# A change to a kernel

A Trainium2 kernel in raw Bass. Each change is traced through the code before it is run; then its result is given, and at the end why.

## The inputs

From the reference program:

~~~python
D_MODEL = 2048
BATCH = 1
SEQ = 512
DEPTH = 1
CHUNK = 64
D_MIX = D_MODEL
ATTN_WIDTH = D_MIX // 2
SSD_WIDTH = D_MIX - ATTN_WIDTH
ATTN_HEAD_DIM = 128
ATTN_Q_HEADS = ATTN_WIDTH // ATTN_HEAD_DIM
ATTN_KV_HEADS = 2
ROPE_THETA = 500000.0
ROPE_PARTIAL_DIV = 4
IDX_HEADS = 16
IDX_HEAD_DIM = 64
IDX_TOPK_MAX = 256
Q_BLOCK = 128
SSD_HEAD_DIM = 64
SSD_HEADS = SSD_WIDTH // SSD_HEAD_DIM
SSD_GROUPS = 4
SSD_HEADS_PER_GROUP = SSD_HEADS // SSD_GROUPS
SSD_STATE = 128
SSD_CONV = 4
SSD_CHUNK = CHUNK
SSD_XBC_WIDTH = SSD_WIDTH + 2 * SSD_GROUPS * SSD_STATE
DEEPNORM_ALPHA = (2.0 * DEPTH) ** 0.25
DEEPNORM_BETA = (8.0 * DEPTH) ** -0.25
LN_EPS = 1e-5
RMS_EPS = 1e-5
IN_WIDTHS = (
    ATTN_Q_HEADS * ATTN_HEAD_DIM,
    ATTN_KV_HEADS * ATTN_HEAD_DIM,
    ATTN_KV_HEADS * ATTN_HEAD_DIM,
    ATTN_WIDTH,
    IDX_HEADS * IDX_HEAD_DIM,
    IDX_HEAD_DIM,
    IDX_HEADS,
    SSD_WIDTH,
    SSD_XBC_WIDTH,
    SSD_HEADS,
)
IN_TOTAL = sum(IN_WIDTHS)
VALUE_COL = 2
def setup_inputs(seed=0):
    out = dict(first_inputs(seed))
    for name, value in second_inputs(seed + 1).items():
        if name != "x":
            out[name + "_2"] = value
    return out
def setup_inputs(seed=0):
    import zlib
    import numpy as np
    out = dict(_drawn_inputs(seed))
    spreads = {}
    factors = {'conv_b': 7.585,
     'ln_b': 3.834,
     'norm1_g_2': 5.291,
     'gm_norm_g_2': 8.0,
     'gm_bs_2': 4.269,
     'q_norm_g_2': 8.0,
     'k_norm_g_2': 8.0,
     'out_norm_g_2': 6.091,
     'norm2_g_2': 4.954,
     'b_group_2': 8.0,
     'b_route_2': 8.0}
    for name, (base, spread) in spreads.items():
        noise = np.random.default_rng([zlib.crc32(name.encode()), seed]).standard_normal(out[name].shape)
        drawn = base * np.exp(spread * noise) if base else spread * noise
        out[name] = __import__('jax').numpy.asarray(drawn.astype(out[name].dtype))
    for name, factor in factors.items():
        out[name] = (out[name] * factor).astype(out[name].dtype)
    return out
~~~

## The kernel

This version passes the check below. Parts that the changes do not touch are left out, as marked.

~~~python
import concourse.bass as bass
from concourse import mybir
from contextlib import ExitStack
import numpy as np
F32 = mybir.dt.float32
I32 = mybir.dt.int32
ALU = mybir.AluOpType
ACT = mybir.ActivationFunctionType
AX = mybir.AxisListType
P = 128
S = 512
D = 2048
TT = S // P
KD = D // P
# ... lines 15 to 30 left out
C_Q, C_K, C_ZA, C_QI, C_KI, C_Z, C_XBC, C_DT = 0, 1024, 1536, 2560, 3584, 3664, 4688, 6736
def host_constants():
# ... lines 33 to 35 left out
    def rope(rot, theta=500000.0):
        half = rot // 2
# ... lines 38 to 64 left out
    at, cols, out = 0, {}, []
    for name, a in parts.items():
        a = np.ascontiguousarray(a).astype(np.float32)
        cols[name] = (at, at + a.shape[1])
# ... lines 69 to 72 left out
class Steps:
    def __init__(self, eng, own):
        self.eng, self.own, self.n, self.last, self.counts = eng, own, 0, None, {}
    def do(self, ins, sem=None, value=None):
        if sem is None:
            self.n += 1
            ins.then_inc(self.own, 1)
            self.last = (self.own, self.n)
        else:
            if value is None:
                value = self.counts[sem.name] = self.counts.get(sem.name, 0) + 1
            ins.then_inc(sem, 1)
            self.last = (sem, value)
    def settle(self):
        self.eng.wait_ge(*self.last)
def program(nc, a, out):
    ctx = ExitStack()
    with ctx:
# ... lines 91 to 93 left out
        def sem(name):
            if name not in sems:
                sems[name] = ctx.enter_context(nc.semaphore(name))
            return sems[name]
        RX = sb("RX", [P, 8192])
        RH = sb("RH", [P, 8192])
        RM = sb("RM", [P, 8192])
        RW = sb("RW", [P, 8192])
        RA = sb("RA", [P, 10240])
        RG = sb("RG", [P, 6144])
# ... lines 104 to 108 left out
        H = RH[:, :].rearrange("p (t d) -> p t d", t=TT)
        Hx = RH[:, :].rearrange("p (t k q) -> p t k q", t=TT, k=KD)
        M = RM[:, :].rearrange("p (k t) -> p k t", k=KD)
        W = RW[:, :].rearrange("p (s k n) -> p s k n", s=4, k=8)
# ... lines 113 to 119 left out
        SL = RA[:, 2048:4096].rearrange("p (s t) -> p s t", s=4)
        CV = RA[:, 4096:5120].rearrange("p (s t) -> p s t", s=2)
        RAWS = [RA[:, b:b + 2048].rearrange("p (s t) -> p s t", s=4) for b in (5120, 7168)]
        sums_x = [RM[:, 2048 * n:2048 * n + 2048].rearrange("p (k t) -> p k t", k=8) for n in range(4)]
        sums_late = sums_x[0:2] + [RG[:, b:b + 2048].rearrange("p (k t) -> p k t", k=8) for b in (2048, 4096)]
# ... lines 125 to 130 stand in the diff
        xdd = RA[:, 4096:6144].rearrange("p (s e) -> p s e", s=2)
        Hst = RA[:, 6144:7168]
        Dm = RA[:, 7168:8192].rearrange("p (s r l) -> p s r l", s=2, r=SR)
# ... lines 134 to 139 left out
        kiT = sb("kiT", [P, S])[:, :]
        V = RA[:, 1536:2560].rearrange("p (t e) -> p t e", t=TT)
# ... lines 142 to 162 left out
        yT = RM[:, 0:4096].rearrange("p (k t) -> p k t", k=8)
# ... lines 164 to 169 left out
        gate = RG[:, 4096:6144]
# ... lines 171 to 188 left out
        XP = RM[:, 4096:8192].rearrange("p (k t) -> p k t", k=8)
# ... lines 190 to 237 left out
        br = sb("br", [P, 36])
# ... lines 239 to 290 left out
        chunks = [("xbc", w_in, C_XBC + 512 * i, 512, 16, False) for i in range(4)]
        chunks += [("small", w_in, None, 96, 16, True)]
        chunks += [("z", w_in, C_Z + 512 * i, 512, 16, True) for i in range(2)]
        chunks += [("qi", w_in, C_QI + 512 * i, 512, 16, True) for i in range(2)]
        chunks += [("q", w_in, C_Q + 512 * i, 512, 16, True) for i in range(2)]
        chunks += [("kv", w_in, C_K, 512, 16, True)]
        chunks += [("za", w_in, C_ZA + 512 * i, 512, 16, False) for i in range(2)]
        chunks += [("out", w_out, 512 * i, 512, 16, True) for i in range(4)]
        chunks += [(k, w_in2, c, 512, 16, True) for k, c in (("q2", 1024), ("k2", 1536), ("v2", 2048), ("va", 512), ("ua", 0))]
        chunks += [("out2", w_out2, 512 * i, 512, 8, True) for i in range(4)]
        first = {}
        for n, ch in enumerate(chunks):
# ... lines 303 to 314 stand in the diff
            if c in FAST or len(order) == len({h for h, _ in order}):
                return order
            return [(h, n if slots[2 * h] < slots[2 * h + 1] else 1 - n) for h, n in order]
        loads, load_of, release_of = [], {}, {}
        landed = [0, 0, 0, 0]
        slots_in_turn = [0, 1, 2, 3]
        for c, ch in enumerate(chunks):
            for q in loading(c, slots_in_turn[len(loads):len(loads) + len(quarters(c))]):
                s = slots_in_turn[len(loads)]
                landed[s] += 32 if ch[0] in ("small", "out2") else 16
                load_of[c, q] = (s, landed[s])
                loads.append((c, q))
# ... lines 327 to 336 stand in the diff
            tokens, h = int(name[1]) - 1, int(name[2]) - 1
            at = 8 * (1 - h) if c in FAST_OUT else 8 * h
            return act[:, at:at + 8, 256 * tokens:256 * tokens + 256]
        def z_part(c, tokens, columns):
            at = 4 * (c - Z_AT) + 2 * columns
            return Zk[:, 2 * tokens:2 * tokens + 2, at:at + 2, :]
        def both_quarters(c, h, k):
# ... lines 344 to 349 stand in the diff
            use[key] = (b, times[b])
            times[b] += 1
# ... lines 352 to 355 left out
        def posts(c):
            kind = chunks[c][0]
# ... lines 358 to 383 left out
        IX_AT = first["q"]
# ... lines 385 to 400 left out
        KV_AT = att_step(3)
        SB_AT = first["va"]
# ... lines 403 to 409 stand in the diff
        for kt in range(KD):
            plan_aux(("xT", kt))
# ... lines 412 to 504 left out
                plan("slots0", 5)
                plan("slots", 6)
# ... lines 507 to 514 stand in the diff
        def filled(eng, key):
            b, n = use[key]
            eng.wait_ge(bank_full[b], n + 1)
            return ps[b]
        def freed(key):
            b, n = use[key]
            return bank_free[b], n + 1
# ... lines 522 to 553 left out
        def _(sp):
# ... lines 555 to 591 left out
            for c, q in loads:
                kind, w, col, width, kk, _ = chunks[c]
                h, half = q
# ... lines 595 to 601 left out
                if kind == "small":
                    sp.dma_start(W[:, s, :, 0:80], rows[:, 8 * h:8 * h + 8, C_KI:C_KI + 80]).then_inc(w_landed[s], 16)
                    sp.dma_start(W[:, s, :, 80:96], rows[:, 8 * h:8 * h + 8, C_DT:C_DT + 16]).then_inc(w_landed[s], 16)
                elif kind == "out2":
                    for part in range(2):
                        at = 4 * (1 - part)
                        sp.dma_start(W[:, s, 4 * part:4 * part + 4, :], rows[:, at:at + 4, col + 256 * half:col + 256 * half + 256]).then_inc(w_landed[s], 16)
                else:
                    at = 8 * (1 - h) if kind == "out" else 8 * h
                    sp.dma_start(W[:, s, :, :], rows[:, at:at + 8, col + 256 * half:col + 256 * half + 256]).then_inc(w_landed[s], 16)
# ... lines 612 to 620 left out
                if n == 1:
                    sp.dma_start(H[:, :, 512:1024], x_rows[:, :, 512:1024]).then_inc(sem("x_part"), 16)
                if n == 2:
                    sp.dma_start(H[:, :, 1024:D], x_rows[:, :, 1024:D]).then_inc(x_landed, 16)
# ... lines 625 to 627 left out
                if n == 4:
                    for dst, src in SMALL[1:]:
                        sp.dma_start(dst, src).then_inc(small_landed, 16)
# ... lines 631 to 680 left out
        def _(pool):
# ... lines 682 to 714 left out
            for h in range(2):
                part = slice(1024 * h, 1024 * h + 1024)
                pool.dma_start(WR[:, 8 * h:8 * h + 8, 0:4], a["w_group_2"][0, part].rearrange("(q j) n -> q j n", j=8)).then_inc(sem("router_landed"), 16)
                pool.dma_start(WR[:, 8 * h:8 * h + 8, 4:36], a["w_route_2"][0, part].rearrange("(q j) n -> q j n", j=8)).then_inc(sem("router_landed"), 16)
            xn2_rows = xn2_d.rearrange("t (h d) -> (t h) d", h=2)
            out_rows = out[0].rearrange("t (h d) -> (t h) d", h=2)
            def gather(w, index):
                pool.indirect_dma_start(out=xg[w], out_offset=None, in_=xn2_rows, in_offset=bass.IndirectOffsetOnAxis(ap=index, axis=0),
                                        bounds_check=2 * S - 1, oob_is_err=False).then_inc(sem(f"xg_landed{w}"), 16)
            def scatter(w, index):
                pool.indirect_dma_start(out=out_rows, out_offset=bass.IndirectOffsetOnAxis(ap=index, axis=0), in_=yb[w], in_offset=None,
                                        bounds_check=2 * S - 1, oob_is_err=False, compute_op=ALU.add).then_inc(sem(f"y_added{w}"), 16)
# ... lines 727 to 765 left out
        def _(pe):
# ... lines 767 to 774 left out
            last = [None]
# ... lines 776 to 860 left out
            def beside(c, kt):
# ... lines 862 to 885 left out
                for k in TURN_ROWS_AT.get((c, kt), ()):
                    pe.wait_ge(sem("part_ready"), 8)
# ... lines 888 to 923 left out
            def project(c):
# ... lines 925 to 927 left out
                for kt in range(kk):
# ... lines 929 to 932 left out
                    if c == first["out2"]:
                        pe.wait_ge(*freed(("yT", kt)))
# ... lines 935 to 939 left out
                    for j in range(4):
# ... lines 941 to 958 left out
                        if kt == kk - 1:
                            full(ins, key)
                            if j == 3:
                                pe.wait_ge(*last[0])
                                pe.sem_inc(slot_free, 1 if kind == "small" else 2)
                    beside(c, kt)
            def project_first():
                banks = [claim(("P", 0, j)) for j in range(4)]
                for q in quarters(0):
# ... lines 968 to 984 left out
                    if h == 1:
                        pe.wait_ge(*last[0])
                        pe.sem_inc(slot_free, 1)
            def project_seven(c):
                token_major = chunks[c][5]
                kt = 0
                for n, (name, factor, q, _) in enumerate(SEVEN):
# ... lines 992 to 994 left out
                    if factor[0] == "S":
                        pe.wait_ge(sem("left_sums"), left_sums(c, factor))
                    if name in ("M1", "M2", "M3"):
                        s, count = load_of[c, q]
# ... lines 999 to 1017 stand in the diff
                act = {"out": M, "out2": yT}.get(chunks[c][0], X)
                kk = chunks[c][4]
                for j in range(4):
# ... lines 1021 to 1024 left out
                    for q in quarters(c):
                        h, n = q
                        if j == 0:
                            s, count = load_of[c, q]
# ... lines 1029 to 1037 left out
                    if j == 3:
                        pe.wait_ge(*last[0])
                        pe.sem_inc(slot_free, 1)
# ... lines 1041 to 1050 left out
            def turn_rows(tt):
                pe.wait_ge(sem("part_ready"), 13 + tt)
                for q in range(2):
                    transposes(("hS", tt, q), [Hh[:, tt, 1, 4 * q + j, :] for j in range(4)])
            def route_first():
                bk = claim("LT")
                pe.wait_ge(sem("router_folded"), 1)
                for k in range(8):
                    pe.wait_ge(*freed(("hR", k)))
# ... lines 1060 to 1062 left out
            def route_rows(tt):
# ... lines 1064 to 1066 left out
                for j in range(8):
                    lo = 64 * (j % 2)
                    ins = nc.tensor.matmul(bk[lo:lo + 36, tt * P:(tt + 1) * P], WR[:, 8 + j, :], XS[tt % 2][:, j, :], start=False, stop=tt == 3 and j >= 6,
                                           skip_group_check=True)
# ... lines 1071 to 1085 left out
            def post(c):
                kind = chunks[c][0]
                i = c - first[kind]
                for key in posts(c):
                    j = key[2]
                    if kind == "xbc":
                        pe.wait_ge(sem("silu_done"), 4 * i + j + 1)
                        src = SL[:, j, :] if i < 2 else bfm[:, j, :]
# ... lines 1094 to 1157 left out
            nc.tensor.matmul(bk[:, 0:P], C["before"], EM.rearrange("p t e -> p (t e)"), start=True, stop=False, skip_group_check=True)
# ... lines 1159 to 1248 left out
        def _(act):
# ... lines 1250 to 1252 left out
            act.dma_start(H[:, :, 0:512], x_rows[:, :, 0:512]).then_inc(sem("ident_landed"), 16)
# ... lines 1254 to 1261 left out
            def take_product(c, name, dst, func, done=None):
                key = ("P", c, name)
                src = pair(filled(act, key))
                if chunks[c][0] == "z":
                    src = src.rearrange("p t (k e) -> p t k e", k=2)
                fn(dst, src, func, *freed(key))
                if done is not None:
                    act.wait_ge(*freed(key))
                    act.sem_inc(done, 1)
# ... lines 1271 to 1274 left out
            def take_post(c):
                kind = chunks[c][0]
                i = c - first[kind]
                for key in posts(c):
                    j = key[2]
                    bk = filled(act, key)
                    if kind == "xbc":
                        src = bk[:, :].rearrange("p (t e) -> p t e", t=TT)
# ... lines 1283 to 1292 left out
            def work(c):
                kind = chunks[c][0]
                i = c - first[kind]
                for j in range(4):
# ... lines 1297 to 1320 left out
                    elif kind in ("q2", "k2"):
                        if c not in FAST:
                            fn(T2[:, j, :], filled(act, key)[:, :], ACT.Copy, *freed(key))
                        if j == 3:
                            for tt in range(TT):
                                for name in (("M2", "M3") if tt < 2 else ("M4",)) if c in FAST else (tt,):
                                    act.wait_ge(*freed(("P", c, name)))
                                fn(SQ[:, tt, :], T2[:, tt, :], ACT.Square)
                    elif kind == "out2":
# ... lines 1330 to 1336 stand in the diff
                if kind in ("q2", "k2"):
                    act.wait_ge(sem("mean_ready"), ("q2", "k2").index(kind) + 1)
                    fn(rs[:, 0:16], rs[:, 0:16], ACT.Sqrt, sem("root_ready"))
            def square_part(i, j):
                act.wait_ge(sem("part_ready"), 4 * i + j + 1)
                fn(junk, H[:, j, i * 512:(i + 1) * 512], ACT.Square, accum_out=ss[:, 4 * j + i:4 * j + i + 1])
                st.settle()
                act.sem_inc(sem("part_squared"), 1)
# ... lines 1345 to 1362 left out
            def last_rows():
# ... lines 1364 to 1378 left out
                fn(LTs[0:36, :], filled(act, "LT")[0:36, :], ACT.Copy, sem("logits_taken"))
                act.wait_ge(sem("row_scaled"), 1)
                store_row(3)
                for u in range(2):
                    fn(xg[u], C["ones"][:, 0:1].to_broadcast([P, 1024]), ACT.Copy, sem("xg_zero"), scale=0.0)
                for tt in range(TT):
                    act.dma_start(out[0, tt * P:(tt + 1) * P, :], H[:, tt, :]).then_inc(sem("out_stored"), 16)
            def index_relu(part):
                for m in part:
# ... lines 1388 to 1390 left out
                        act.wait_ge(sem("relu_used"), m - len(R) + 1)
                    nk = (i + 1) * P
# ... lines 1393 to 1398 stand in the diff
                    d12, d22 = V[:, 0:2, :], V[:, 2:4, :]
                elif kind == "out":
                    d12, d22 = out_parts[0:2]
                elif kind == "k2":
# ... lines 1403 to 1410 stand in the diff
                    if kind == "k2":
                        act.wait_ge(*freed(("hT", 3, 0)))
                    if kind == "v2" or c - 1 in FAST and kind in ("qi", "q") and chunks[c - 1][0] in ("qi", "q"):
                        act.wait_ge(*freed(("P", c - 1, "M4")))
                    take_product(c, "M1", d12, ACT.Copy)
                if kt == 4:
                    take_product(c, "M5", d22, ACT.Copy)
                if kt == 10 and kind == "z":
                    take_product(c, "M2", z_part(c, 0, 0), ACT.Silu, sem("z_ready"))
                elif kt == 10 and kind in ("k2", "v2"):
                    take_product(c, "M2", (T2 if kind == "k2" else V2)[:, 0:2, 0:256], ACT.Copy)
                elif kt == 10 and kind != "out":
# ... lines 1423 to 1428 left out
                    act.wait_ge(*freed(("P", c, "M2")))
                    act.sem_inc(sem("copied"), 1)
# ... lines 1431 to 1440 left out
            def squares(i):
# ... lines 1442 to 1445 left out
                act.sem_inc(sem("ms_summed"), 1)
# ... lines 1447 to 1480 left out
            def exps(u):
# ... lines 1482 to 1488 left out
                act.sem_inc(sem("exp_done"), 1)
            def load_rows():
                for tt in range(TT):
                    act.dma_start(H[:, tt, :], a["x"][0, tt * P:(tt + 1) * P, :]).then_inc(x_landed, 16)
# ... lines 1493 to 1497 left out
            def weigh(h):
                if h:
                    filled(act, ("O", h - 1))
                for j, made in ((0, 1), (1, 3), (3, 3), (2, 4)):
                    act.wait_ge(sem("log_a_ready"), 4 * h + made)
                    bk = ps[use["Z", h, (0, 1, 2, 1)[j]][0]]
                    src = bk[:, 384:512] if j == 3 else bk[:, 0:S - P * j]
                    fn(tri(ATall, j), src, ACT.Exp, *(freed(("Z", h, (0, 1, 2, 1)[j])) if j != 1 else (None, None)))
                act.wait_ge(*freed(("Z", h, 2)))
                act.sem_inc(sem("a_ready"), 1)
# ... lines 1508 to 1521 left out
            def gated2():
# ... lines 1523 to 1526 left out
                for half in range(2):
                    act.dma_start(gate2[64 * half:64 * half + 64, :], gates_d[1, 1024 * half:1024 * half + 1024].partition_broadcast(64)).then_inc(sem("gate2_landed"), 16)
            def stage(n):
                for c in STAGES[n]:
# ... lines 1531 to 1548 left out
                    if c == SB_AT + 1:
# ... lines 1550 to 1554 left out
                        act.dma_start(gate, bcast_row(gates_d[0])).then_inc(sem("gate_landed"), 16)
# ... lines 1556 to 1568 left out
                    for kt in range(KD):
# ... lines 1570 to 1587 left out
                        if (c, kt) == TURN_QI_AT:
                            take_post(c - 1)
                            st.settle()
                            act.sem_inc(sem("index_turned"), 1)
# ... lines 1592 to 1614 left out
            def standard_row(tt):
# ... lines 1616 to 1618 left out
                fn(H[:, tt, :], H[:, tt, :], ACT.Identity, sem("standard_row"), scale=rs[:, tt:tt + 1], bias=mv[:, tt, 0:1])
            def square_row(tt):
# ... lines 1621 to 1624 left out
                fn(XR[tt], H[:, tt, :], ACT.Square, sem("squares_done"), accum_out=ss[:, tt:tt + 1])
            def normal_row(tt):
# ... lines 1627 to 1629 left out
                fn(XR[tt], H[:, tt, :], ACT.Copy, sem("xn_tile"), scale=ss[:, 8 + tt:9 + tt])
# ... lines 1631 to 1681 left out
        def _(dve):
            v = nc.vector
            st = Steps(dve, sem("dve_done"))
            def tt_(dst, x, y, op, s=None, n=None):
                st.do(v.tensor_tensor(dst, x, y, op), s, n)
# ... lines 1687 to 1696 left out
            def mod_steps(n):
                for _ in range(n):
# ... lines 1699 to 1709 left out
                    if kt == KD - 1:
                        st.settle()
                        dve.sem_inc(mod_ready, 1)
# ... lines 1713 to 1732 left out
            def time_steps():
# ... lines 1734 to 1740 left out
                stt(dtA[:, :, :], dt_[:, :, :], -1.0, ea[:, :].unsqueeze(1).to_broadcast([P, TT, 16]), ALU.mult, ALU.mult, s=sem("dtA_ready"))
# ... lines 1742 to 1747 left out
            def index_sums(part):
                for m in part:
# ... lines 1750 to 1758 left out
                    else:
                        dve.wait_ge(sem("relu_used"), IX.index((hd - 1, i)) + 1)
# ... lines 1761 to 1809 left out
            def product(c, name):
                return pair(filled(dve, ("P", c, name)))
            def sum_left(c):
                A = {x: left(c, x) for x in ("A11", "A12", "A21", "A22", "S1", "S2", "S3", "S4")}
                tt_(A["S1"], A["A21"], A["A22"], ALU.add, sem("left_sums"))
                dve.wait_ge(*st.last)
                tt_(A["S2"], A["S1"], A["A11"], ALU.subtract, sem("left_sums"))
                dve.wait_ge(*st.last)
                sum_left_rest(c)
# ... lines 1819 to 1826 left out
            def other_sums(c):
                s, count = load_of[c, (1, 1)]
                dve.wait_ge(w_landed[s], count)
                filled(dve, ("P", c, "M5"))
                dve.wait_ge(sem("right_sums"), 3 * FAST.index(c) + 1)
                b11, b12, b21, b22 = (quarter(c, q) for q in ((0, 0), (0, 1), (1, 0), (1, 1)))
                tt_(b12, b22, b12, ALU.subtract, sem("right_sums"))
                dve.wait_ge(sem("right_sums"), 3 * FAST.index(c) + 2)
                tt_(b11, b12, b11, ALU.subtract)
                filled(dve, ("P", c, "M2"))
                tt_(b21, b21, b12, ALU.subtract)
                st.settle()
                dve.sem_inc(sem("right_sums"), 1)
            def parts(c):
# ... lines 1841 to 1849 left out
                if kind == "k2":
                    d12, d22, d21 = key_parts
                    return [d12, d21, d22] + [T2[:, 2 * t:2 * t + 2, 256 * n:256 * n + 256] for t, n in ((0, 1), (1, 0), (1, 1))]
                d12, d22 = T_PARTS[c >= IX_AT]
                return [d12, T[:, 2:4, 0:256], d22, T[:, 0:2, 256:512], T[:, 2:4, 0:256], T[:, 2:4, 256:512]]
            def combine(c, kt):
                d12, d21, d22, r12, r21, r22 = parts(c)
# ... lines 1857 to 1859 left out
                if kt == 11:
                    dve.wait_ge(*freed(("P", c, "M1")))
                    tt_(d12, d12, ended("M6"), ALU.add, *freed(("P", c, "M6")))
                if kt == 13:
                    dve.wait_ge(*freed(("P", c, "M6")))
# ... lines 1865 to 1871 left out
                    dve.wait_ge(*freed(("P", c, "M7")))
                    dve.wait_ge(*freed(("P", c, "M5")))
# ... lines 1874 to 1876 left out
            def combine_out(c, kt):
# ... lines 1878 to 1881 left out
                d12, d22, d21 = out_parts
                if kt == 8:
                    stt(h(0, 0), h(0, 0), ALPHA, product(c, "M2"), ALU.mult, ALU.add, *freed(("P", c, "M2")))
                if kt == 11:
                    dve.wait_ge(*freed(("P", c, "M1")))
                    tt_(d12, d12, product(c, "M6"), ALU.add, *freed(("P", c, "M6")))
                    dve.wait_ge(*freed(("P", c, "M6")))
                    stt(h(0, 1), h(0, 1), ALPHA, d12, ALU.mult, ALU.add)
                if kt == 13:
# ... lines 1891 to 1893 left out
                    dve.wait_ge(*freed(("P", c, "M7")))
                    dve.wait_ge(*freed(("P", c, "M5")))
                    tt_(d22, d22, d21, ALU.add)
                    stt(h(1, 0), h(1, 0), ALPHA, d21, ALU.mult, ALU.add)
                    st.settle()
                    stt(h(1, 1), h(1, 1), ALPHA, d22, ALU.mult, ALU.add)
                if kt == KD:
                    st.settle()
                    tt_(h(1, 0), h(1, 0), product(c, "M4"), ALU.add, *freed(("P", c, "M4")))
                    for name in ("M2", "M3", "M4"):
# ... lines 1904 to 1909 stand in the diff
                    part = H[:, tt, 1536:2048]
                    stt(part, part, ALPHA, filled(dve, key)[:, :], ALU.mult, ALU.add, *freed(key))
                    dve.wait_ge(*st.last)
                    st.do(v.bn_stats(bst[:, tt, 3, :], part))
# ... lines 1914 to 1966 left out
            def work(c):
                kind = chunks[c][0]
                i = c - first[kind]
                if kind == "xbc":
                    for j in range(4):
# ... lines 1972 to 1987 left out
                        dve.sem_inc(sem("conv_done"), 1)
                elif kind == "small":
# ... lines 1990 to 1996 left out
                    dve.sem_inc(sem("ki_ready"), 1)
                elif kind in ("q", "kv", "qi"):
                    dve.wait_ge(sem("copied"), c - first["qi"] + 2)
                    dve.wait_ge(*freed(("P", c, "M3")))
                    dve.wait_ge(*freed(("P", c, "M4")))
# ... lines 2002 to 2008 left out
                    dve.sem_inc(sem("rope_ready"), 1)
                elif kind == "out":
                    if i == 0:
                        dve.wait_ge(x_landed, 16 + 16 * TT)
                    for tt in range(TT):
                        key = ("P", c, tt)
                        part = H[:, tt, i * 512:(i + 1) * 512]
# ... lines 2016 to 2018 left out
                elif kind in ("q2", "k2"):
                    n = ("q2", "k2").index(kind)
# ... lines 2021 to 2026 left out
                    x = T2[:, :, :].rearrange("p t (h d) -> p (t h) d", d=P)
                    tt_(x, x, per(rs[:, 0:16], [P, 16, P]), ALU.mult, sem("norm_ready"))
# ... lines 2029 to 2041 stand in the diff
                tt_(gtmp, filled(dve, key)[:, :], gate[:, cols], ALU.mult, *freed(key))
                dve.wait_ge(*freed(key))
                part = H[:, tt, cols]
                tt_(part, part, gtmp, ALU.add, sem("part_ready"))
                st.settle()
            def fold_router():
                dve.wait_ge(sem("router_landed"), 64)
                stt(G2[:, :], MV[:, 4, :], 1.0, n2g[:, :], ALU.add, ALU.mult)
                tt_(WRsh, WR, per(MV[:, 3, :], [P, KD, 36]), ALU.mult)
# ... lines 2051 to 2057 stand in the diff
                if tt >= 2:
                    dve.wait_ge(sem("rows_routed"), tt - 1)
                st.do(v.tensor_copy(XS[tt % 2][:, 4:8, :], bk[:, :].rearrange("p (j t) -> p j t", j=4)), *freed(key))
# ... lines 2061 to 2065 left out
            def last_rows(c):
# ... lines 2067 to 2079 left out
                ts(XNs[3], H[:, 3, :], rs[:, 19:20], None, ALU.mult, s=sem("row_scaled"))
# ... lines 2081 to 2083 left out
            def clamp(i):
# ... lines 2085 to 2089 left out
                dve.sem_inc(sem("clamped"), 1)
            def middle(i):
# ... lines 2092 to 2097 left out
                dve.sem_inc(sem("decay_ready"), 1)
            def back(i):
                c, g = divmod(i, SG)
                cols = slice(g * 256, (g + 1) * 256)
# ... lines 2102 to 2112 left out
                if i < 12:
# ... lines 2114 to 2123 left out
                    dve.sem_inc(sem("state_ready"), 1)
            def gate_rows():
# ... lines 2126 to 2132 left out
                for c in range(TT):
                    z = Zk[:, c].rearrange("p (g k) e -> p g k e", k=2)
                    tt_(z, z, rs[:, 4 * c:4 * c + 4].unsqueeze(2).unsqueeze(3).to_broadcast([P, 4, 2, P]), ALU.mult, sem("gated_ready"))
# ... lines 2136 to 2178 left out
            def negative_abs(h):
# ... lines 2180 to 2187 left out
                dve.sem_inc(sem("abs_ready"), 1)
            def softplus(h):
# ... lines 2190 to 2192 left out
                for j in range(4):
                    part = tri(SPall, j)[:, 0:P]
                    tt_(part, part, C["before"], ALU.mult)
                st.settle()
                dve.sem_inc(sem("fail_ready"), 1)
# ... lines 2198 to 2219 left out
            def va_scale():
# ... lines 2221 to 2224 left out
                tt_(VA, VA, gmg[:, :].unsqueeze(1).to_broadcast([P, TT, 512]), ALU.mult, sem("va_ready"))
            def gate_spatial():
                dve.wait_ge(sem("copied"), 10)
                for tt in range(TT):
                    key = ("SPG", tt)
                    bk = filled(dve, key)
                    for g in range(4):
                        cols = slice(g * P, (g + 1) * P)
# ... lines 2233 to 2247 left out
                dve.sem_inc(sem("spatial_ready"), 1)
            def stage(n):
                for c in STAGES[n]:
# ... lines 2251 to 2282 left out
                    if c == first["out"]:
                        filled(dve, ("P", c - 1, 3))
                        dve.wait_ge(sem("attended"), 8)
                        sum_left(c + 1)
                    if c == FIRST_IN:
                        for q in range(4):
                            dve.wait_ge(*freed(("hT", 3, q)))
                        sum_left(c + 1)
                    for x in range(TT):
# ... lines 2292 to 2300 stand in the diff
                        if 0 <= c - ZA_AT < 2:
                            attend(KD * (c - ZA_AT) + kt)
                        if (c, kt) in FRONT_AT:
# ... lines 2304 to 2315 left out
                        if (c, kt) in CHOOSE_AT:
                            choose(CHOOSE_AT.index((c, kt)))
                        mod_steps(MODS_AT.get((c, kt), 0))
                    if c == ZA_AT + 1:
                        gate_heads(1)
# ... lines 2321 to 2327 stand in the diff
                        out_last(c)
                    elif c == LAST2:
# ... lines 2330 to 2336 stand in the diff
            dve.wait_ge(sem("row_root"), 4)
            for x, half in enumerate((L, L2)):
                turned = filled(dve, ("LTT", x))[:, 0:144].rearrange("p (t e) -> p t e", t=TT)
                tt_(half, turned, per(rs[:, 16:20], [P, TT, 36]), ALU.mult, *freed(("LTT", x)))
            for x in range(2):
                dve.wait_ge(*freed(("LTT", x)))
            tt_(L2, L2, br[:, :].unsqueeze(1).to_broadcast([P, TT, 36]), ALU.add)
# ... lines 2344 to 2398 left out
            tt_(spots, rank_[:, :].unsqueeze(2).unsqueeze(2).to_broadcast([P, 8, 2, BLK]), spot_no, ALU.is_equal, sem("first_onehots"))
# ... lines 2400 to 2403 left out
            def index_columns(found, key, lo, hi):
                cols = slice(lo, hi)
# ... lines 2406 to 2413 left out
            dve.sem_inc(sem("first_tables"), 1)
# ... lines 2415 to 2456 left out
            def take_turned(w, taken):
                for n in range(2):
                    part = slice(4 * n, 4 * n + 4)
# ... lines 2460 to 2467 left out
            def take_y(u, weight):
                for n in range(2):
                    part = slice(n * 512, (n + 1) * 512)
# ... lines 2471 to 2499 left out
            dve.sem_inc(sem("onehots_ready"), 1)
# ... lines 2501 to 2506 left out
            dve.sem_inc(sem("order_known"), 1)
            def overflow():
# ... lines 2509 to 2517 left out
                dve.sem_inc(sem("over_known"), 1)
# ... lines 2519 to 2525 left out
            dve.sem_inc(sem("tables_ready"), 1)
# ... lines 2527 to 2574 left out
~~~

## The check

Each version is built for the chip and then run in the instruction-level simulator with its race detector on. The run must end, and the outputs must be finite and agree with the reference within bounds. A version can fail by a data race, a semaphore race, a deadlock, NaN or inf, wrong values, a read of memory that it has not written, or a refusal by the build. The simulator fills memory that was never written with NaN and refuses most reads of bytes that still belong to an earlier tile.

## Change 1, to the kernel above

~~~diff
--- before.py
+++ after.py
@@ -125,6 +125,8 @@
         T_PARTS = {first: [RA[:, b:b + 512].rearrange("p (t e) -> p t e", t=2) for b in (1024, second)] for first, second in ((0, 4096), (1, 9600))}
         sums_out = [RX[:, 2048 * n:2048 * n + 2048].rearrange("p (k t) -> p k t", k=8) for n in range(4)]
         sums_in = [RM[:, b:b + 2048].rearrange("p (k t) -> p k t", k=8) for b in (4096, 6144)] + [RA[:, b:b + 2048].rearrange("p (k t) -> p k t", k=8) for b in (0, 2048)]
+        sums_tail = [RA[:, b:b + 1024].rearrange("p (k t) -> p k t", k=4) for b in (0, 1024, 4096, 5120)]
+        tail_parts = [RA[:, b:b + 512].rearrange("p (t e) -> p t e", t=2) for b in (6144, 6656, 7168, 9600)]
         key_parts = [RA[:, 6144 + 512 * n:6656 + 512 * n].rearrange("p (t e) -> p t e", t=2) for n in range(3)]
         out_parts = [RA[:, 4096 + 512 * n:4608 + 512 * n].rearrange("p (t e) -> p t e", t=2) for n in range(3)]
         xdt = RA[:, 2048:4096].rearrange("p (s e) -> p s e", s=2)
@@ -303,12 +305,15 @@
             first.setdefault(ch[0], n)
         FAST_X, FAST_OUT = [1, 2, 3] + list(range(first["z"], first["za"])), [first["out"] + 1, first["out"] + 2]
         FAST_IN = [first["k2"], first["v2"]]
-        FAST = FAST_X + FAST_OUT + FAST_IN
+        FAST_TAIL = [first["out2"] + 1, first["out2"] + 2]
+        FAST = FAST_X + FAST_OUT + FAST_IN + FAST_TAIL
         Z_AT = first["z"]
         def quarters(c):
             kind, kk = chunks[c][0], chunks[c][4]
             return [(h, n) for h in range(kk // 8) for n in range(1 if kind == "small" else 2)]
         def releases(c):
+            if c in FAST_TAIL:
+                return [(0, 1), (0, 0)]
             return [(1, 1), (0, 1), (0, 0), (1, 0)] if c in FAST else quarters(c)
         def loading(c, slots):
             order = quarters(c)
@@ -327,10 +332,18 @@
             for q in releases(c):
                 release_of[c, q] = len(slots_in_turn) - 3
                 slots_in_turn.append(load_of[c, q][0])
+        for c in FAST_TAIL:
+            for n in range(2):
+                load_of[c, (1, n)] = load_of[c, (0, n)]
         last_release = [max(release_of[x] for x in loads if load_of[x][0] == s) for s in range(4)]
         SEVEN = (("M1", "A11", (0, 0), 0), ("M5", "S1", (0, 1), 1), ("M2", "A12", (1, 0), 0), ("M3", "S4", (1, 1), 1),
                  ("M6", "S2", (0, 1), 2), ("M7", "S3", (0, 0), 3), ("M4", "A22", (1, 0), 0))
         def left(c, name):
+            if c in FAST_TAIL:
+                if name[0] == "S":
+                    return sums_tail[int(name[1]) - 1]
+                tokens, h = int(name[1]) - 1, int(name[2]) - 1
+                return yT[:, 4 * h:4 * h + 4, 256 * tokens:256 * tokens + 256]
             act, sums = (M, sums_out) if c in FAST_OUT else (X, sums_in if c in FAST_IN else sums_late if c >= Z_AT else sums_x)
             if name[0] == "S":
                 return sums[int(name[1]) - 1]
@@ -344,6 +357,8 @@
             lo, hi = load_of[c, (h, 0)][0], load_of[c, (h, 1)][0]
             return W[:, lo:hi + 1:hi - lo, k, :]
         def quarter(c, q):
+            if c in FAST_TAIL:
+                return W[:, load_of[c, q][0], 4 * q[0]:4 * q[0] + 4, :]
             return W[:, load_of[c, q][0], :, :]
         use, times = {}, [0] * 8
         def plan(key, b):
@@ -403,7 +418,7 @@
         SCORES_AT, LOGA_AT, SUMS_AT, HEAD_AT, SPATIAL_AT = {1: 0, 7: 1, 13: 2, 19: 3}, {5: 0, 11: 1, 17: 2, 24: 3}, {7: 0, 13: 1, 19: 2, 26: 3}, {11: 0, 18: 1, 23: 2, 30: 3}, 31
         GATED2_AT = (first["out2"], 3)
         FOLD_AT = (first["out2"] + 1, 6)
-        TURN_ROWS_AT = {(first["out2"] + 2, 2 + n): (2 * n, 2 * n + 1) for n in range(4)}
+        TURN_ROWS_AT = {(first["out2"] + 2, 3 + n): (2 * n, 2 * n + 1) for n in range(4)}
         LAST2 = first["out2"] + 3
         WS_TURN_AT = 9
         CHOOSE_AT = [(IX_AT + 1, kt) for kt in (3, 4, 7, 8, 9, 10, 11)] + [(IX_AT + 2, kt) for kt in (1, 2, 3, 7, 8, 9, 10, 11, 13)]
@@ -507,8 +522,8 @@
         LEFT_ORDER = ("S1", "S2", "S4", "S3")
         LATE_WORK = [c for c in FAST if chunks[c][0] in ("qi", "q", "kv")]
         def left_sums(c, name):
-            if c in FAST_OUT or c in FAST_IN:
-                return (7 if c in FAST_OUT else 11) + LEFT_ORDER.index(name)
+            if c in FAST_OUT or c in FAST_IN or c in FAST_TAIL:
+                return (7 if c in FAST_OUT else 11 if c in FAST_IN else 15) + LEFT_ORDER.index(name)
             return {"S4": 5, "S3": 6}[name] if c >= Z_AT and name in ("S3", "S4") else LEFT_ORDER.index(name) + 1
         bank_full = [sem(f"bank_full{i}") for i in range(8)]
         bank_free = [sem(f"bank_free{i}") for i in range(8)]
@@ -999,19 +1014,20 @@
                         pe.wait_ge(w_landed[s], count)
                     elif name in ("M5", "M6", "M7"):
                         pe.wait_ge(sem("right_sums"), 3 * FAST.index(c) + ("M5", "M6", "M7").index(name) + 1)
-                    for k in range(8):
+                    half = chunks[c][4] // 2
+                    for k in range(half):
                         for j in range(2):
                             part, tile = slice(256 * j, 256 * j + 256), slice(j * P, j * P + P)
                             x, y = (a[:, k, tile], b[:, k, :]) if token_major else (b[:, k, tile], a[:, k, :])
-                            ins = nc.tensor.matmul(bk[:, part], x, y, start=name not in ("M2", "M3") and k + j == 0, stop=k == 7, skip_group_check=True)
-                            if k + j == 0 and name in ("M6", "M7", "M4"):
+                            ins = nc.tensor.matmul(bk[:, part], x, y, start=name not in ("M2", "M3") and k + j == 0, stop=k == half - 1, skip_group_check=True)
+                            if k + j == 0 and name in (("M7",) if c in FAST_TAIL else ("M6", "M7", "M4")):
                                 ins.then_inc(slot_free, 1)
-                            if k == 7 and j == 1:
+                            if k == half - 1 and j == 1:
                                 full(ins, ("P", c, name))
                                 if name == "M4":
                                     pe.wait_ge(*last[0])
                                     pe.sem_inc(slot_free, 1)
-                            if (16 * n + 2 * k + j + 1) % 7 == 0:
+                            if (2 * half * n + 2 * k + j + 1) % 7 == 0:
                                 beside(c, kt)
                                 kt += 1
             def project_tiles(c, between):
@@ -1330,7 +1346,8 @@
                         if i == 2 and j == 0:
                             for k in range(1, 8, 2):
                                 fn(XP[:, k, :], filled(act, ("hR", k))[:, :], ACT.Copy, *freed(("hR", k)))
-                        square_part(i, j)
+                        if i != 1:
+                            square_part(i, j)
                 if kind in ("small", "va", "q2", "k2", "ua"):
                     st.settle()
                     act.sem_inc(sem("copied"), 1)
@@ -1393,6 +1410,7 @@
                     fn(R[m % len(R)][:, 0:nk], bk[:, 0:nk], ACT.Relu, *freed(("IX", i, hd)))
             def early_products(c, kt):
                 kind = chunks[c][0]
+                d12 = d22 = None
                 if kind == "z":
                     d12, d22 = z_part(c, 0, 1), z_part(c, 1, 1)
                 elif kind == "kv":
@@ -1403,8 +1421,19 @@
                     d12, d22 = key_parts[0:2]
                 elif kind == "v2":
                     d12, d22 = V2[:, 0:2, 256:512], V2[:, 2:4, 256:512]
-                else:
+                elif kind != "out2":
                     d12, d22 = T_PARTS[c >= IX_AT]
+                if kind == "out2":
+                    if kt == 1:
+                        if c == FAST_TAIL[1]:
+                            act.wait_ge(*freed(("P", c - 1, "M4")))
+                        take_product(c, "M1", tail_parts[0], ACT.Copy)
+                    if kt == 3:
+                        take_product(c, "M5", tail_parts[1], ACT.Copy)
+                        if c == FAST_TAIL[1]:
+                            for j in range(TT):
+                                square_part(1, j)
+                    return
                 if kt == 2:
                     if kind == "out" and FAST_OUT.index(c):
                         act.wait_ge(*freed(("P", c - 1, "M4")))
@@ -1904,6 +1933,37 @@
                         dve.wait_ge(*freed(("P", c, name)))
                     for tt in range(TT):
                         st.do(v.bn_stats(bst[:, tt, i, :], H[:, tt, i * 512:(i + 1) * 512]))
+            def combine_tail(c, kt):
+                i = c - first["out2"]
+                d12, d22, d21, part = tail_parts
+                def add(tokens, columns, src, s=None, n=None):
+                    cols = slice(512 * i + 256 * columns, 512 * i + 256 * columns + 256)
+                    tt_(part, src, gate[:, cols].unsqueeze(1).to_broadcast([P, 2, 256]), ALU.mult, s, n)
+                    dve.wait_ge(*st.last)
+                    tt_(H[:, 2 * tokens:2 * tokens + 2, cols], H[:, 2 * tokens:2 * tokens + 2, cols], part, ALU.add)
+                    st.settle()
+                if kt == 4:
+                    add(0, 0, product(c, "M2"), *freed(("P", c, "M2")))
+                if kt == 6:
+                    dve.wait_ge(*freed(("P", c, "M1")))
+                    tt_(d12, d12, product(c, "M6"), ALU.add, *freed(("P", c, "M6")))
+                if kt == 7:
+                    dve.wait_ge(*freed(("P", c, "M6")))
+                    tt_(d21, d12, product(c, "M7"), ALU.add, *freed(("P", c, "M7")))
+                    tt_(d12, d12, product(c, "M3"), ALU.add, *freed(("P", c, "M3")))
+                    dve.wait_ge(*freed(("P", c, "M3")))
+                    add(0, 1, d12)
+                    dve.sem_inc(sem("part_ready"), 2)
+                    dve.wait_ge(*freed(("P", c, "M7")))
+                    dve.wait_ge(*freed(("P", c, "M5")))
+                    tt_(d22, d22, d21, ALU.add)
+                    st.settle()
+                    add(1, 1, d22)
+                if kt == KD:
+                    tt_(d21, d21, product(c, "M4"), ALU.add)
+                    st.settle()
+                    add(1, 0, d21, *freed(("P", c, "M4")))
+                    dve.sem_inc(sem("part_ready"), 2)
             def out_last(c):
                 def residual(tt):
                     key = ("P", c, tt)
@@ -2029,13 +2089,10 @@
                 elif kind == "out2":
                     if i == 0:
                         dve.wait_ge(sem("gate_landed"), 16)
-                    if i == 1:
-                        fold_router()
-                    if i == 2:
-                        for k in range(0, 8, 2):
-                            st.do(v.tensor_copy(XP[:, k, :], filled(dve, ("hR", k))[:, :]), *freed(("hR", k)))
                     for tt in range(TT):
                         add_part(c, tt)
+            def take_block(k):
+                st.do(v.tensor_copy(XP[:, k, :], filled(dve, ("hR", k))[:, :]), *freed(("hR", k)))
             def add_part(c, tt):
                 key = ("P", c, tt)
                 cols = slice((c - first["out2"]) * 512, (c - first["out2"] + 1) * 512)
@@ -2051,7 +2108,6 @@
                 st.settle()
                 st.do(v.tensor_reduce(wsh, WRsh.rearrange("p k e -> p e k"), AX.X, ALU.add), sem("shift_folded"))
                 tt_(WR, WR, per(G2[:, :], [P, KD, 36]), ALU.mult, sem("router_folded"))
-                tt_(br[:, :], br[:, :], filled(dve, "fold")[:, 0:36], ALU.add, *freed("fold"))
             def take_rows(tt):
                 key = ("hS", tt, 1)
                 bk = filled(dve, key)
@@ -2292,9 +2348,24 @@
                         if (c, x) in MODSUM_TILE:
                             mod_take(MODSUM_TILE[c, x])
                     for kt in range(KD):
-                        if c in FAST and kt == 5:
+                        if c == first["out2"] and kt == 6:
+                            for k in range(8):
+                                dve.wait_ge(*freed(("yT", k)))
+                            sum_left(c + 1)
+                        if c == FAST_TAIL[0] and kt == 0:
+                            fold_router()
+                        if c in FAST_TAIL and kt == 3:
+                            if c == FAST_TAIL[1]:
+                                take_block(0)
                             other_sums(c)
-                        if c in FAST and kt in (8, 11, 13):
+                            if c == FAST_TAIL[1]:
+                                for k in range(2, 8, 2):
+                                    take_block(k)
+                        if c in FAST_TAIL and kt in (4, 6, 7):
+                            combine_tail(c, kt)
+                        if c in FAST and c not in FAST_TAIL and kt == 5:
+                            other_sums(c)
+                        if c in FAST and c not in FAST_TAIL and kt in (8, 11, 13):
                             (combine_out if c in FAST_OUT else combine)(c, kt)
                         if (c, kt) in MODSUM_AT:
                             mod_take(MODSUM_AT[c, kt])
@@ -2321,7 +2392,9 @@
                     if c and c + 1 in FAST:
                         first_sum(c + 1)
                     if c in FAST:
-                        (combine_out if c in FAST_OUT else combine)(c, KD)
+                        (combine_out if c in FAST_OUT else combine_tail if c in FAST_TAIL else combine)(c, KD)
+                    if c == FAST_TAIL[0]:
+                        tt_(br[:, :], br[:, :], filled(dve, "fold")[:, 0:36], ALU.add, *freed("fold"))
                     if c in MODSUM:
                         mod_take(MODSUM[c])
                     if c == LAST_OUT:
@@ -2330,7 +2403,7 @@
                         last_rows(c)
                     elif chunks[c][0] == "xbc":
                         work(c)
-                    elif c not in LATE_WORK and c not in FAST_OUT:
+                    elif c not in LATE_WORK and c not in FAST_OUT and c not in FAST_TAIL:
                         work(c)
             stage(0)
             stage(1)
~~~

### Trace

1. Hunks in order.
- New views in RA: `sums_tail` at 0, 1024, 4096 and 5120 (1024 columns each). `tail_parts` at 6144, 6656, 7168 and 9600 (512 each).
- `FAST_TAIL` = out2+1 and out2+2, appended to `FAST`. `releases` gives two entries for them.
- `load_of[c, (1, n)]` aliases `(0, n)`. `left` and `quarter` return four-block pieces.
- `TURN_ROWS_AT` moves from kt 2..5 to kt 3..6.
- `left_sums` base becomes 15 for the tail.
- `project_seven` runs `half` = 4 blocks per product; slot releases move.
- ACT: `square_part` for i = 1 moves into `early_products` of the next chunk. M1 and M5 are copied to `tail_parts`.
- DVE: `combine_tail` and `take_block` are new; `fold_router` and the `br` add move; the stage loop is rewired.

2. Do the weight slots still hold what each product reads? For the tail, `quarters` gives (0,0) and (0,1), and `quarter` picks blocks `4 * q[0]` to +4. M1 and M2 share slot A (blocks 0..3, then 4..7); M5 and M3 share slot B. SP adds 32 to `landed` for an out2 slot, through two DMAs of 16, so the full count covers both halves. The load puts rows 4..7 in blocks 0..3. Whether `yT` stores its blocks in that order is in left-out lines, so nothing is claimed there.

3. Slot releases. Slot B's last reader is M6, and the increment rides on M7's first matmul; the Trainium skill's TensorE page says matmuls complete in program order. Slot A's last reader is M4, and its release follows `pe.wait_ge(*last[0])`. That is two increments for two entries in `releases`, in order (0,1), (0,0). This agrees.

4. Arithmetic of the seven products. M2 accumulates on M1 (bank index 0) and M3 on M5 (index 1). `other_sums` makes b12 = B22-T1 = T2, b11 = T2-B11 and b21 = B21-T2.
- `d12` = P1+P6.
- `d21` = d12+P7.
- C12 = d12+(P5+P3).
- C22 = P5+d21.
- C21 = d21+M4.
These match the older `combine_out`. Overwriting b12 waits for `filled(M5)`, and overwriting b21 waits for `filled(M2)`.

5. Counts. `left_sums`: the earlier groups end at 14, and four more give 15..18. `part_ready`: chunk 0 gives 4, tail 0 gives 2+2 = 8, tail 1 gives 10 then 12, and `turn_rows` waits for 13+tt. `square_part(1, j)` waits 5..8 during tail 1; `square_part(2, j)` waits 9..12. All can be met. The increment at 10 follows `add(0,0)` and `add(0,1)`, both settled, so token rows 0 and 1 are complete.

6. Reuse of `tail_parts[0]` by ACT in tail 1. ACT first waits for `freed(("P", c - 1, "M4"))`. That increment rides on the multiply reading `d21`, after `add(0,1)` and `add(1,1)` have settled. M1's and M5's copies are therefore ordered behind the old reads. What else lives in those RA ranges before tail 0 is left out.

7. Side work of PE. The condition is now `(8 * n + 2 * k + j + 1) % 7 == 0`, over 56 matmuls.
- count 7: kt 0, in M1.
- 14, 21: kt 1 and 2, in M5 and M2.
- 28: kt 3, n = 3, k = 1, j = 1, in M3.
- 35: kt 4, in M6.
- 42: kt 5, in M7.
- 49: kt 6, n = 6, k = 0, j = 0, after M4's first matmul.
- 56: kt 7.
So in tail 1, `TURN_ROWS_AT` puts hR 0,1 in M3, hR 2,3 in M6, hR 4,5 in M7, and hR 6,7 behind M4's first matmul.

8. DVE in tail 1 at kt 3: `take_block(0)`, `other_sums(c)`, then `for k in range(2, 8, 2): take_block(k)`. Only then comes `combine_tail(c, 4)`. Can each wait be met?
- `take_block(0)` waits for hR0, sent in M3: reachable, as M1, M5, M2 and M3 need only the first right sum.
- `other_sums` waits for M5 and M2: met. It lets M6 and M7 go.
- `take_block(2)` waits for hR2, in M6: met.
- `take_block(4)` waits for hR4, in M7 (index 3): met if that bank is free from the previous chunk.
- `take_block(6)` waits for hR6, which needs M4's first matmul.

9. Can M4 start? `SEVEN` gives M4 index 0 in its last field, the same as M1 and M2; M6 has 2 and M7 has 3. M4 is not among the accumulating names, so it starts its bank afresh and must claim it after M2 is taken. M2's only taker in the tail is `add(0, 0, product(c, "M2"), *freed(("P", c, "M2")))` at DVE kt 4. ACT's out2 branch takes M1 and M5 and returns. DVE's instructions stay in order, so this add sits behind `take_block(6)`.

10. The cycle: PE before M4 waits for M2's bank to be freed. DVE would free it after `take_block(6)`. `take_block(6)` waits for hR6's bank to be full. PE issues hR6 only in `beside(c, 6)`, after M4's first matmul. No other engine increments either semaphore for those keys. The planning loop and the claim line are left out, but the last field of `SEVEN` is unused in `project_seven` (`_`), which fits a bank index; a claim that did not wait would overwrite M2 unread.

11. Does tail 0 have the same loop? FOLD_AT is also at kt 6, behind M4's first matmul. There `filled(dve, "fold")` was moved after `combine_tail(c, KD)`, by which time M2 has been freed, and `fold_router` at kt 0 waits for nothing of PE's tail products. No cycle there.

12. ACT in tail 1: M1 and M5, then `square_part(1, j)` on 8, already reached; the odd hR blocks are taken in `work`. ACT cannot free M2, so it does not break the cycle.

13. Weighing: the arithmetic, slots and counts hold. Unseen RA overlaps are only possible faults, while the wait between M4 and `take_block(6)` holds on every schedule if index 0 is M4's bank. The forecast is a hang in chunk out2+2.

Verdict before the run: it deadlocks (chance of passing: 14 in 100).

### Result

The version deadlocked.

~~~text
DeadlockException: Deadlock detected!
simulate(): machine quiescent with 15 timeline(s) still parked — deadlock:
  Core 0: PE waits for DVE, DVE waits for PE.
  The program has branches, so an instruction said to be still to come may never run.
  Core 0: PE is stuck at I-6142 (Matmult, kernel.py:1022): bank_free2 (Sem110) is 40 and must be >= 41. DVE I-12919 (TensorTensor, kernel.py:1715) would add 1, but comes 1 instruction after I-12917, where DVE is stuck; 2 more instructions would add to it.
  Core 0: DVE is stuck at I-12917 (TensorCopy, kernel.py:2095): bank_full4 (Sem104) is 59 and must be >= 60. PE I-6148 (Matmult, kernel.py:794) would add 1, but comes 5 instructions after I-6142, where PE is stuck; 4 more instructions would add to it.
  Core 0: ACT is stuck at I-9913 (Activation, kernel.py:1268): bank_full5 (Sem105) is 74 and must be >= 75. PE I-6154 (Mat
~~~

## Trying a fix

Step 10's cycle: PE's I-6142 is M4's first matmul, wanting bank_free2 at 41 from DVE's M2 add, I-12919; DVE's I-12917 is `take_block(6)`, wanting bank_full4 at 60. A separate slip: `add_part` settles on stale `part_ready` counts 5..8, truly 13..16.

~~~diff
--- before.py
+++ after.py
@@ -2100,5 +2100,5 @@
                 dve.wait_ge(*freed(key))
                 part = H[:, tt, cols]
-                tt_(part, part, gtmp, ALU.add, sem("part_ready"))
+                tt_(part, part, gtmp, ALU.add, sem("part_ready"), 4 * (c - first["out2"]) + tt + 1)
                 st.settle()
             def fold_router():
@@ -2360,8 +2360,10 @@
                             other_sums(c)
                             if c == FAST_TAIL[1]:
-                                for k in range(2, 8, 2):
+                                for k in range(2, 6, 2):
                                     take_block(k)
                         if c in FAST_TAIL and kt in (4, 6, 7):
                             combine_tail(c, kt)
+                            if c == FAST_TAIL[1] and kt == 4:
+                                take_block(6)
                         if c in FAST and c not in FAST_TAIL and kt == 5:
                             other_sums(c)
~~~

DVE now frees M2's bank before it asks for hR6, so M4 can start and hR6 can follow; blocks 2 and 4 come before M4 and keep their place. The corrected count makes each settle real, if `last_rows` adds token rows in order. The remaining risk is a fault the hang hid: an RA range still in use, or a race in the last chunk. A pass is more likely than not. Chance of passing: 70 in 100.

The patched version passed the check.

The pass confirms that freeing M2's bank before `take_block(6)` cures the cycle; the patched version was not run on a chip. It gives up taking block 6 at kt 3. The new count in `add_part` was not tested alone, and the stale 5..8 assumes that the left-out lines of `last_rows` call it, so that slip is unproven. `TURN_ROWS_AT` back at `2 + n` would put hR6 in M7, ahead of M4, which may mend the cycle too; that was not run.

## Why change 1 failed

The deciding rule comes from the code and the message: an engine runs its waits in order, so a wait may not stand ahead of an increment that the other engine needs before it can reach the awaited count. Before the change, the blocks were taken in `work(c)` and this chunk did not go through `project_seven`, so no M4 waited there for M2's bank. A chip would hang too: the Trainium skill's page on debugging hangs lists unsatisfiable semaphore waits as a cause.

The trace in hindsight. The trace's forecast was right, and steps 7 to 10 decided it. Step 10 inferred the bank index and the waiting claim with those lines left out; the message shows that M4's first matmul waits for a bank which a DVE TensorTensor frees, and the pass bears this out. Step 12 agrees with ACT being parked as well, freeing nothing that PE needs. Steps 5 and 13 checked the values that `part_ready` reaches, but not the count that `Steps.do` keeps, which a bare `dve.sem_inc` does not advance; if `last_rows` calls `add_part`, its settles there pass early, and that part of "counts hold" was wrong, though it has no part in this hang. The `yT` block order of step 2 and the RA ranges of step 6 rested on left-out lines; the patched version keeps both, so neither fails the check.

To carry over. When a chunk moves to a scheme whose products reuse PSUM banks midway, list for each side transpose the matmul it is issued behind, and, where the consuming engine is also the one that frees that matmul's bank, check that it does so before it waits for the transpose.
